# A change to a kernel

A Trainium2 kernel in raw Bass for eight cores. Each change is traced through the code before it is run; then its result is given, and at the end why.

## The inputs

From the reference program:

~~~python
D_MODEL = 1024
BATCH = 8
SEQ = 2048
DEPTH = 1
DEC_BATCH = 128
DEC_SEQ = 8
MIX_WIDTH = D_MODEL
GLA_WIDTH = MIX_WIDTH // 2
CONV_CH = MIX_WIDTH - GLA_WIDTH
GLA_HEADS = 4
GLA_DV = GLA_WIDTH // GLA_HEADS
GLA_DK = GLA_DV // 2
GLA_KW = GLA_HEADS * GLA_DK
GATE_RANK = 16
GATE_NORM = 16.0
GLA_CHUNK = 16
CONV_K = 3
D_FF = 4 * D_MODEL
N_MOD = 6
EPS = 1e-6
IN_SIZES = (GLA_KW, GLA_KW, GLA_WIDTH, GATE_RANK, GLA_WIDTH, CONV_CH, CONV_CH, CONV_CH)
D_IN_PROJ = 2 * GLA_KW + 2 * GLA_WIDTH + GATE_RANK + 3 * CONV_CH
def setup_inputs(seed: int = 0) -> dict:
    key = jax.random.key(seed)
    ks = jax.random.split(key, 24)
    nrm = lambda k, s, sc: jax.random.normal(k, s, jnp.float32) * sc
    return {
        "x_prompt": nrm(ks[0], (BATCH, SEQ, D_MODEL), 1.0),
        "x_sample": nrm(ks[1], (DEC_BATCH, DEC_SEQ, D_MODEL), 1.0),
        "state_gla": nrm(ks[2], (DEPTH, DEC_BATCH, GLA_HEADS, GLA_DK, GLA_DV), 0.3),
        "state_conv": nrm(ks[3], (DEPTH, DEC_BATCH, CONV_K - 1, CONV_CH), 1.0),
        "c_prompt": nrm(ks[4], (BATCH, D_MODEL), 1.0),
        "c_sample": nrm(ks[5], (DEC_BATCH, D_MODEL), 1.0),
        "w_ada": nrm(ks[6], (DEPTH, D_MODEL, N_MOD * D_MODEL), 0.5 * D_MODEL ** -0.5),
        "b_ada": nrm(ks[7], (DEPTH, N_MOD * D_MODEL), 0.02),
        "norm1_g": 1.0 + nrm(ks[8], (DEPTH, D_MODEL), 0.02),
        "w_in": nrm(ks[9], (DEPTH, D_MODEL, D_IN_PROJ), D_MODEL ** -0.5),
        "w_gate_up": nrm(ks[10], (DEPTH, GATE_RANK, GLA_KW), GATE_RANK ** -0.5),
        "b_gate": nrm(ks[11], (DEPTH, GLA_KW), 0.02),
        "gla_norm_g": 1.0 + nrm(ks[12], (DEPTH, GLA_WIDTH), 0.02),
        "w_conv": nrm(ks[13], (DEPTH, CONV_K, CONV_CH), CONV_K ** -0.5),
        "w_out": nrm(ks[14], (DEPTH, MIX_WIDTH, D_MODEL), MIX_WIDTH ** -0.5),
        "norm2_g": 1.0 + nrm(ks[15], (DEPTH, D_MODEL), 0.02),
        "w_up": nrm(ks[16], (DEPTH, D_MODEL, D_FF), D_MODEL ** -0.5),
        "w_down": nrm(ks[17], (DEPTH, D_FF, D_MODEL), D_FF ** -0.5),
        "final_g": 1.0 + nrm(ks[18], (D_MODEL,), 0.02),
    }
~~~

## The kernel

This version passes the check below. Parts that the changes do not touch are left out, as marked.

~~~python
from contextlib import ExitStack
import numpy as np
import ml_dtypes
import concourse.bass as bass
import concourse.mybir as mybir
from concourse.bass_utils import run_bass_kernel_spmd
F32 = mybir.dt.float32
BF16 = mybir.dt.bfloat16
AF = mybir.ActivationFunctionType
ALU = mybir.AluOpType
EPS = 1e-6
NCORES = 8
D = 1024
DIN = 3088
DFF = 4096
NE = 8
ESZ = DFF // NE
NT = 17
LAST = NT - 1
NX = 5
NB = 4
SPOS = 9
LAG = 3
NBLK = 9
NU = NBLK * NE
DT = NT + 4
VECS = (1, 0, 2, 4, 3, 5)
VEC_SLOT = {0: 0, 1: 1, 3: 2, 4: 3}
ADA_SLOT = (0, 1, 2, 0, 1, 2, 1, 2, 0, 1, 2, 0)
ADA_USE = [ADA_SLOT[:j + 1].count(ADA_SLOT[j]) for j in range(12)]
MOD_AT = {6: 6, 7: 7, 8: 9, 9: 8, 10: 10, 12: 11}
def V(apobj, dims):
    return bass.AP(apobj.tensor, apobj.offset, [list(apobj.ap[0])] + [list(d) for d in dims])
C_BG, C_WC, C_NG, C_GG, C_BA, C_EP, C_ES, C_SMT = 0, 2, 14, 30, 34, 82, 210, 338
NCF = 354
CB_ID, CB_MP, CB_MS, CB_SP, CB_SS = 0, 128, 256, 384, 640
NCB = 896
# ... lines 38 to 50 left out
    cb[:, CB_MS:CB_MS + 128] = (s <= t) & (s // 8 == t // 8)
    cb[:, CB_SP:CB_SP + 256] = (np.arange(256)[None, :] % 128 != 0)
    cb[:, CB_SS:CB_SS + 256] = (np.arange(256)[None, :] % 8 != 0)
    return cf, cb.astype(ml_dtypes.bfloat16)
def row_of(i):
    return i if i < SPOS else i - 1
def block_tiles(b):
    return [j for j in (2 * b, 2 * b + 1) if j < NT]
SEL_IN = {5: (10, 0), 6: (10, 1), 7: (11, 0), 8: (11, 1)}
def evac_after(u):
    d = u - LAG
    return d // NE if d >= 0 and d % NE == NE - 1 else None
def norms_in(u):
    b, e = u // NE, u % NE
    first, second = (2, 6) if b else (6, 7)
    if e in (first, second) and b + 1 < NBLK:
        j = 2 * (b + 1) + (e == second)
        if j < NT:
            return [NT + j]
    return []
def x_slot(n):
    return n if n < 7 else (n - 7) % NX
def x_use(n):
    return len([m for m in range(n + 1) if x_slot(m) == x_slot(n)])
def late_outs(k):
    return {5: (0, 1, None), 6: (2, 3, 4)}.get(k, (k - 2 if k > 6 else None, None, None))
def pe_order():
    yield "bT", 0
    yield "bT", 1
    yield "mod", 0
    yield "bT", 2
    yield "bT", 3
    yield "mod", 1
    yield "vpart", 0
    yield "mod", 2
    yield "vpart", 1
    yield "mod", 3
    yield "vpart", 2
    yield "vpart", 3
    yield "bgu", 0
    yield "bgu", 1
    for m in range(4):
        yield "bqk", m
    yield "r", 0
    yield "r", 1
    yield "att", 0
    yield "r", 2
    yield "r", 3
    yield "bH", 0
    yield "o", 0
    yield "kv", 0
    for c in (1, 2, 3):
        yield "bH", c
    yield "att", 1
    yield "oT", 0
    yield "T", 4
    yield "bC", 0
    yield "o", 1
    yield "kv", 1
    for c in (1, 2, 3):
        yield "bC", c
    yield "att", 2
    yield "oT", 1
    for k in range(NB, NT):
        head, mid, end = late_outs(k)
        yield "gz", k
        yield "H", k
        if head is not None:
            yield "out", head
        if k > NB:
            yield "att", k - 1
            yield "C", k
        yield "gu", k
        yield "v", k
        if k == NB:
            yield "o", 2
            yield "kv", 2
            yield "mod", 4
            yield "bB", 0
            yield "bB", 1
            yield "mod", 5
            yield "bB", 2
            yield "att", 3
# ... lines 134 to 155 left out
        if k in MOD_AT:
            yield "mod", MOD_AT[k]
        if k == NB:
            yield "B", k
# ... lines 160 to 180 left out
    yield "oT", LAST
    yield "up", 4
    yield "out", LAST
    yield "down", 0
    yield "down", 1
    for u in range(5, NU + LAG):
        if u < NU:
            yield "up", u
            for n in norms_in(u):
                if n < DT:
                    yield "T", n
        if u in SEL_IN:
            yield "sel", SEL_IN[u]
        yield "down", u - LAG
def vparts(q):
    return {0: [(-1, (0,)), (0, (0,)), (1, (0,)), (2, (0,))],
            1: [(-1, (1,)), (0, (1,)), (1, (1,)), (2, (1,)), (3, (0, 1))]}.get(q, [(j, (q,)) for j in range(-1, NB)])
def block_size(u):
    return 128 * len(block_tiles(u // NE))
def fills_of(u):
    return 4 * block_size(u) // 512
BANK = {"gz": 0, "gu": 0, "mod": 0, "v": 1, "oT": 1, "C": 2, "r": 3,
        "att": 4, "o": 4, "qk": 5, "kT": 5, "kv": 5, "B": 6, "T": 7, "H": 7}
UPS = (0, 1, 6, 7)
FIRST = (2, 3, 6, 7, 0)
def bank_uses():
    used, fills = {}, [0] * 8
    ring = [0]
    ring_first = [0]
    def use(key, bank):
        fills[bank] += 1
        used[key] = (bank, fills[bank])
    def next_up():
        ring[0] += 1
        return UPS[(ring[0] - 1) % 4]
    for what, i in pe_order():
        if what == "vpart":
            for j, quarters in vparts(i):
                if 0 in quarters:
                    use(("bgz", 0) if j < 0 else ("v", j), (2, 3, 1, 4, 5)[j + 1])
        elif what == "bgu":
            use((what, i), 6 + i)
        elif what in ("bqk", "bH", "bC", "bB") or (what == "r" and i < NB) or (what == "mod" and i in (4, 5)):
            use((what, i), FIRST[ring_first[0] % 5])
            ring_first[0] += 1
        elif what == "mod" and i < 4:
            use(("mod", i), 0)
        elif what == "bT":
            if i == NB - 1:
                for q in range(4):
                    use(("bT", q), 4 + q)
        elif what == "T":
            bank = 7 if i != NT else 2
            if i > NT + 1:
                bank = next_up()
            use(("T", i), bank)
        elif what == "sel":
            use(("sel", i), next_up() if i[0] >= 10 else {(4, 1): 3, (5, 1): 6}.get(i, 0))
        elif what == "out":
            use(("out", i, 0), 3 if i in (1, 3) else 2)
            use(("out", i, 1), 2 if i in (1, 3) else 3)
        elif what == "att":
            use(("kT", i), 5)
            use(("att", i), 4)
        elif what == "kvs":
            use((what, i), 0 if i == 6 else (5, 1)[i % 2])
        elif what == "up":
            for f in range(fills_of(i)):
                use(("up", i, f), next_up())
        elif what == "down":
            if i % NE == 0:
                for t in range(len(block_tiles(i // NE))):
                    for half in range(2):
# ... lines 254 to 257 left out
def build_program():
    nc = bass.Bass("TRN2", target_bir_lowering=False)
    def din(name, shape, dt=F32):
        return nc.dram_tensor(name, list(shape), dt, kind="ExternalInput").ap()
    def dout(name, shape):
        return nc.dram_tensor(name, list(shape), F32, kind="ExternalOutput").ap()
# ... lines 264 to 285 left out
    x1d = nc.dram_tensor("x1_spill", [NT * 128, D], F32, kind="Internal").ap()
    U = bank_uses()
    with ExitStack() as es:
        E = es.enter_context
        def sb(name, shape, dt=F32):
            return E(nc.sbuf_tensor(name, list(shape), dt))
        def sem(name):
            return E(nc.semaphore(name))
        wmix = sb("wmix", [128, 4224 + 5 * 4096 + 8192], BF16)
        wpre = sb("wpre", [128, 6 * 4096], BF16)
        late = sb("late", [128, 4096])
        w_vg = wmix[:, 0:4224].rearrange("p (k n) -> p k n", k=8)
        mix_chunk = [wmix[:, 4224 + 4096 * i:4224 + 4096 * (i + 1)] for i in range(7)]
        w_H, w_C, w_r, w_B, w_qk = [mix_chunk[i].rearrange("p (k n) -> p k n", k=8) for i in range(5)]
# ... lines 300 to 318 left out
        G = [sb("G_p", [128, D]), sb("G_s", [128, D])]
# ... lines 320 to 367 left out
        ss4 = sb("ss4", [128, 12])
        epsb = sb("epsb", [128, 1])
        eps_ap = epsb[:, 0:1]
        def flat(t):
            return t[:, :, :].rearrange("p a b -> p (a b)")
        aT = [flat(hT[0]), flat(hT[1]), flat(za).bitcast(BF16), flat(zb).bitcast(BF16), flat(hin).bitcast(BF16)]
        pb = [E(nc.psum_tensor(f"pb{i}", [128, 512], F32)) for i in range(8)]
        pbb = [p[:, :].bitcast(BF16) for p in pb]
        ident_b = cst_b[:, CB_ID:CB_ID + 128]
        in_cst, in_cst2, in_cT, in_brow, in_us = sem("in_cst"), sem("in_cst2"), sem("in_cT"), sem("in_b_row"), sem("in_u_s")
        in_ada = [sem(f"in_ada{i}") for i in range(3)]
        in_vg = [sem(f"in_w_vg{i}") for i in range(2)]
        in_H, in_C, in_r, in_B, in_qk = [sem(f"in_w_{n}") for n in ("H", "C", "r", "B", "qk")]
        in_wo = sem("in_w_out")
        in_up = [sem(f"in_up{e}") for e in range(NE)]
        in_dn = [sem(f"in_dn{e}") for e in range(NE)]
        in_x = [sem(f"in_x{i}") for i in range(NX + 2)]
        in_xfirst = [sem(f"in_xfirst{i}") for i in range(NB + 1)]
        out_x = [sem(f"out_x{i}") for i in range(NX + 2)]
        in_sg, in_fg = sem("in_sg"), sem("in_fg")
        out_gs, out_cs, out_cp, out_gp = sem("out_glas"), sem("out_convs"), sem("out_convp"), sem("out_glap")
        full = [sem(f"bank_full{i}") for i in range(8)]
        free = [sem(f"bank_free{i}") for i in range(8)]
        cleared, nbg_neg, c_exp, c_sig, c_silu = [sem(n) for n in ("cleared", "nbg_neg", "c_exp", "c_sig", "c_silu")]
        modpost, qm_clear = sem("modpost"), sem("qm_clear")
        tap_c, tap_b, z_first = sem("tap_c"), sem("tap_b"), sem("z_first")
        sq_done, ln_done, rstd_ready, mod_s = sem("sq_done"), sem("ln_done"), sem("rstd_ready"), sem("mod_s")
        xn_ready, xn_read = sem("xn_ready"), sem("xn_read")
        er_exp, er_ln, er_sig, srr_ready = sem("er_exp"), sem("er_ln"), sem("er_sig"), sem("srr_ready")
        z_a, z_b, z_ab, z_c, z_ready, u_shift, u_state = [sem(n) for n in ("z_a", "z_b", "z_ab", "z_c", "z_ready", "u_shift", "u_state")]
        el_ready, cum_ready, eq_ready, ek_ready = sem("el_ready"), sem("cum_ready"), sem("eq_ready"), sem("ek_ready")
        qin_ready = sem("qin_ready")
        qm_ready, qm_read, km_ready, sg_cast, sg_ready = [sem(n) for n in ("qm_ready", "qm_read", "km_ready", "sg_cast", "sg_ready")]
        o_sq, o_ln, o_rstd = sem("o_sq"), sem("o_ln"), sem("o_rstd")
        S_cast, T_ready = sem("S_cast"), sem("T_ready")
        x1_added, y_added, f_sq, f_ln, f_rstd, fin_done = [sem(n) for n in ("x1_added", "y_added", "f_sq", "f_ln", "f_rstd", "fin_done")]
        relu_done = sem("relu_done")
        y_last, f_half = sem("y_last"), sem("f_half")
        in_T, h2_ready, h2_scaled = [sem(f"in_T{i}") for i in range(2)], sem("h2_ready"), sem("h2_scaled")
        block = E(nc.Block())
        CONSTS_IN = 16 * 3
        def mod_bc(slot):
            return V(modT[:, slot, 0, 1:2], [[17, 8], [1, 16], [0, 8]])
        def by_seq(v):
            return v.rearrange("p (k s t) -> p k s t", k=8, s=16)
        def part(i):
            return slice(128 * i, 128 * (i + 1))
        def h_dst(n, kc):
            if n < NB:
                return hTb[:, kc, part(n)]
            if n < NT:
                return hT[n % 2][:, kc, :]
            j = n - NT
            return h2T[(j // 2) % 2][:, kc, (j % 2) * 128:(j % 2 + 1) * 128]
        def v_of(i):
            return v_b4[:, 512 * i:512 * (i + 1)] if i < NB else v_bf[i % 2]
        def sr_of(i):
            return f5[:, 512 * i:512 * (i + 1)] if i < NB else sr[i % 2]
        def er_of(i):
            return flat(hin) if i < NB and i % 2 else er[:, :]
        def mix_of(i, kc):
            return mixTb[:, kc, part(i)] if i < NB else mixT[i % 2][:, kc, :]
        def qin_of(i, hh):
            return qinb[hh][:, :, part(i)] if i < NB else qinz[hh]
        def kin_of(i):
            return kinb[:, :, part(i)] if i < NB else kin
        def eq_last(i, c):
            t = 512 * c + 128 * i + 127
            return eqb[:, t:t + 1] if i < NB else eq[i % 2][:, c, 127:128]
        def gates(i):
            return 1 if i < NB else i - NB + 2
        def qins(i):
            return 2 * (i - NB + 1)
        def conv_no(i):
            return i - NB + 1
        U_SHIFTS = LAST - NB + 1
        def h2_tile(j):
            return h2T[(j // 2) % 2][:, :, (j % 2) * 128:(j % 2 + 1) * 128]
        def transposed(n):
            return in_T[n % 2], 16 * len([m for m in range(DT, n + 1) if m % 2 == n % 2])
        def h2_count(j):
            return len([m for m in range(DT - NT, j + 1) if m != SPOS])
        RELU = {}
        FILLS = [(u, f) for u in range(NU) for f in range(fills_of(u))]
        for u, f in FILLS:
            RELU[u, f] = len(RELU) + 1
        def tensor_program(pe):
            def filled(key):
                pe.wait_ge(full[U[key][0]], U[key][1])
            def emptied(key):
                pe.wait_ge(free[U[key][0]], U[key][1])
            def take(key):
                b, n = U[key]
                if n > 1:
                    pe.wait_ge(free[b], n - 1)
                return b
            def group(b, out, lhsT, rhs, nk, signal=True):
                for kc in range(nk):
                    m = pe.matmul(out, lhsT=lhsT(kc), rhs=rhs(kc), start=(kc == 0), stop=(kc == nk - 1))
                if signal:
                    m.then_inc(full[b], 1)
            def by_feature(key, w, h):
                b = take(key)
                for j in range(4):
                    group(b, pb[b][:, j * 128:(j + 1) * 128], lambda kc: w[:, kc, j * 128:(j + 1) * 128],
                          lambda kc: h[:, kc, :], 8, j == 3)
            for what, i in pe_order():
                if what == "mod":
                    b = take(("mod", i))
                    pe.wait_ge(c_silu, 1)
                    a = ada[ADA_SLOT[i]]
# ... lines 479 to 482 left out
                                  lambda kc: scT[:, kc, :], 8, h == 3)
                    else:
                        group(b, pb[b][0:17, 0:512], lambda kc: scT[:, kc, :], lambda kc: a[:, kc, :], 8)
                elif what == "sel":
                    j, g = i
                    b = take(("sel", i))
                    emptied(("mod", j))
                    pe.wait_ge(in_brow, 64 if j >= 10 else 32)
                    esel = cst_f[0:18, C_EP:C_EP + 128] if g == 0 else cst_f[0:18, C_ES:C_ES + 128]
                    pe.matmul(pb[b][:, :], lhsT=esel, rhs=modc[j % 2][:, :], start=True, stop=True).then_inc(full[b], 1)
                elif what == "bT":
                    pe.wait_ge(in_cst, CONSTS_IN)
                    pe.wait_ge(xn_ready, i + 1)
                    for kc in range(8):
                        c0 = (kc % 2) * 512 + i * 128
                        t = pe.transpose(out=pbb[4 + kc // 2][:, c0:c0 + 128], in_=xn[i % 2][:, kc * 128:(kc + 1) * 128], identity=ident_b)
                        if i == NB - 1 and kc % 2:
                            t.then_inc(full[4 + kc // 2], 1)
                    if i < NB - 1:
                        t.then_inc(xn_read, 1)
                elif what == "T":
                    b = take(("T", i))
                    pe.wait_ge(in_cst, CONSTS_IN)
                    pe.wait_ge(xn_ready, i + 1)
                    for kc in range(8):
                        t = pe.transpose(out=pbb[b][:, kc * 128:(kc + 1) * 128], in_=xn[i % 2][:, kc * 128:(kc + 1) * 128],
                                         identity=ident_b)
                    t.then_inc(full[b], 1)
                elif what == "gz":
                    b = take(("gz", i))
                    pe.wait_ge(in_vg[1], 16)
                    if i == SPOS:
                        pe.wait_ge(mod_s, 1)
                    else:
                        emptied(("T", i))
                    group(b, pb[b][0:16, 0:128], lambda kc: w_vg[:, kc, 512:528], lambda kc: hT[i % 2][:, kc, :], 8)
                elif what == "vpart":
                    pe.wait_ge(in_vg[i // 2], 16)
                    emptied(("bT", i))
                    for j, quarters in vparts(i):
                        key = ("bgz", 0) if j < 0 else ("v", j)
                        b = take(key) if 0 in quarters else U[key][0]
                        for q in quarters:
                            for kc in (2 * q, 2 * q + 1):
                                if j < 0:
                                    m = pe.matmul(pb[b][0:16, :], lhsT=w_vg[:, kc, 512:528], rhs=hTb[:, kc, :], start=(kc == 0), stop=(kc == 7))
                                else:
                                    m = pe.matmul(pb[b][:, :], lhsT=h_dst(j, kc), rhs=w_vg[:, kc, 0:512], start=(kc == 0), stop=(kc == 7))
                        if i == 3:
                            m.then_inc(full[b], 1)
                elif what == "bgu":
                    b = take((what, i))
                    emptied(("bgz", 0))
                    pe.wait_ge(in_cst, CONSTS_IN)
                    pe.matmul(pb[b][:, :], lhsT=wg_sb[0:16, i * 128:(i + 1) * 128], rhs=gzb, start=True, stop=True).then_inc(full[b], 1)
                elif what in ("bqk", "bH", "bC", "bB"):
                    w, arrived = {"bqk": (w_qk, in_qk), "bH": (w_H, in_H), "bC": (w_C, in_C), "bB": (w_B, in_B)}[what]
                    pe.wait_ge(arrived, 16)
                    b = take((what, i))
                    group(b, pb[b][:, :], lambda kc: w[:, kc, i * 128:(i + 1) * 128], lambda kc: hTb[:, kc, :], 8)
                elif what == "H":
                    pe.wait_ge(in_H, 16)
                    by_feature(("H", i), w_H, hT[i % 2])
                elif what == "C":
                    pe.wait_ge(in_C, 16)
                    by_feature(("C", i), w_C, hT[i % 2])
                elif what == "B":
                    pe.wait_ge(in_B, 16)
                    by_feature(("B", i), w_B, hT[i % 2])
                elif what == "qk":
                    pe.wait_ge(in_qk, 16)
                    by_feature(("qk", i), w_qk, hT[i % 2])
                elif what == "gu":
                    b = take(("gu", i))
                    for c in range(2):
                        m = pe.matmul(pb[b][:, 128 + c * 128:256 + c * 128], lhsT=wg_sb[0:16, c * 128:(c + 1) * 128],
                                      rhs=gz_sb, start=True, stop=True)
                    m.then_inc(full[b], 1)
                elif what == "v":
                    b = take(("v", i))
                    group(b, pb[b][:, :], lambda kc: h_dst(i, kc), lambda kc: w_vg[:, kc, 0:512], 8)
                elif what == "r":
                    b = take(("r", i))
                    pe.wait_ge(in_r, 16)
                    group(b, pb[b][:, :], lambda kc: h_dst(i, kc), lambda kc: w_r[:, kc, :], 8)
                elif what == "att":
                    b = take(("kT", i))
# ... lines 570 to 579 left out
                    for h in range(4):
                        m = pe.matmul(pb[b][:, h * 128:(h + 1) * 128], lhsT=kin_of(i)[:, h // 2, :], rhs=qin_of(i, h % 2)[:, h // 2, :],
                                      start=True, stop=True)
                    m.then_inc(full[b], 1)
                elif what == "o":
# ... lines 585 to 591 left out
                    for h in range(4):
                        ocol = pb[b][:, h * 128:(h + 1) * 128]
                        m = pe.matmul(ocol, lhsT=attm[:, h, :], rhs=v_of(i)[:, h * 128:(h + 1) * 128], start=True, stop=False)
                        if i != SPOS:
                            m = pe.matmul(ocol, lhsT=qin_of(i, h % 2)[:, h // 2, :], rhs=S_bf[:, h // 2, :], start=False, stop=True)
                        else:
                            pe.wait_ge(qm_ready, h + 1)
# ... lines 599 to 603 left out
                elif what == "kv":
                    emptied(("kT", i))
                    b = take(("kv", i))
                    for h in range(4):
                        c, hh = h // 2, h % 2
                        m = pe.matmul(pb[b][hh * 64:(hh + 1) * 64, c * 128:(c + 1) * 128], lhsT=kin_tok[:, h * 64:(h + 1) * 64],
                                      rhs=v_of(i)[:, h * 128:(h + 1) * 128], start=True, stop=True)
                    m.then_inc(full[b], 1)
                elif what == "kvs":
                    b = take((what, i))
                    for q in (2 * i, 2 * i + 1):
                        pe.wait_ge(km_ready, q + 1)
                        for h in range(4):
                            c, hh = h // 2, h % 2
                            c0 = (q % 2) * 256 + c * 128
                            m = pe.matmul(pb[b][hh * 64:(hh + 1) * 64, c0:c0 + 128], lhsT=km[:, q % 8, h * 64:(h + 1) * 64],
                                          rhs=v_of(SPOS)[:, h * 128:(h + 1) * 128], start=True, stop=True)
                    m.then_inc(full[b], 1)
                elif what == "oT":
# ... lines 623 to 634 left out
                elif what == "up":
                    b8, e = i // NE, i % NE
                    T = block_size(i)
# ... lines 638 to 645 left out
                        if b8 == SPOS // 2:
                            pe.wait_ge(mod_s, 2)
                    per = 512 // T
                    for f in range(fills_of(i)):
                        b = take(("up", i, f))
                        for q in range(per):
                            fc = f * per + q
                            group(b, pb[b][:, q * T:(q + 1) * T], lambda kc: wup_sb[e][:, kc, fc * 128:(fc + 1) * 128],
                                  lambda kc: h2T[b8 % 2][:, kc, 0:T], 8, q == per - 1)
                elif what == "down":
                    b8, e = i // NE, i % NE
                    T = block_size(i)
                    if b8 == 0:
                        pe.wait_ge(in_dn[e], 16)
                    for f in range(fills_of(i)):
                        emptied(("up", i, f))
                    parts = [(i, t, half) for t in range(len(block_tiles(b8))) for half in range(2)]
                    if i == NU - 2:
                        parts = [(i, 0, 0)]
                    elif i == NU - 1:
                        parts = [(i, 0, 0), (i - 1, 0, 1), (i, 0, 1)]
                    for u, t, half in parts:
                        e = u % NE
                        key = ("down", b8, t, half)
                        b = take(key) if e == 0 else U[key][0]
                        for kc in range(4):
                            m = pe.matmul(pb[b][:, :], lhsT=aT[u % 5][:, kc * T + t * 128:kc * T + t * 128 + 128],
                                          rhs=wdn_sb[e][:, kc, half * 512:(half + 1) * 512],
                                          start=(e == 0 and kc == 0), stop=(e == NE - 1 and kc == 3))
                        if e == NE - 1:
                            m.then_inc(full[b], 1)
        def act_order():
            yield "silu", 0
            for n in range(4):
                yield "sq", n
            yield "bT", 1
            yield "bT", 3
            yield "sq", 4
            yield "bgz", 0
            yield "v", 0
            yield "bgu", 0
            yield "v", 1
            yield "bln", 0
            yield "v", 2
            yield "beq", 0
            yield "v", 3
            yield "r", 0
            yield "r", 1
            yield "kT", 0
            yield "r", 2
            yield "r", 3
            yield "bH", 0
            yield "bH", 1
            yield "o", 0
            yield "bH", 2
            yield "bH", 3
            yield "kT", 1
            yield "oT", 0
            yield "o", 1
            yield "kT", 2
            yield "oT", 1
            for k in range(NB, NT):
                if k > NB:
                    yield "oT", k - 2
                yield "gz", k
                yield "H", k
                if k == SPOS:
                    yield "sg_cast", 0
                if k == LAST:
                    yield "sq", NT + 1
                if k > NB:
                    yield "kT", k - 1
                yield "gu", k
# ... lines 719 to 760 left out
        def scalar_program(act):
            def filled(key):
                act.wait_ge(full[U[key][0]], U[key][1])
            def emptied(key):
                act.wait_ge(free[U[key][0]], U[key][1])
            fins = 0
            for what, i in act_order():
# ... lines 768 to 776 left out
                    filled(("sel", i))
                    b = U["sel", i][0]
                    if j == 10 and g == 0:
                        emptied(("out", LAST, 0))
                        emptied(("out", LAST, 1))
                    act.activation(out=G[g][:, (j % 2) * 512:(j % 2 + 1) * 512], in_=pb[b][:, :], func=AF.Copy).then_inc(free[b], 1)
                elif what == "sg_cast":
                    act.wait_ge(in_sg, 16)
                    for g in range(4):
                        act.activation(out=Ssbf[:, 4 * g:4 * g + 4, :, :], in_=sg[:, 4 * g:4 * g + 4, :, :], func=AF.Copy).then_inc(sg_cast, 1)
                elif what == "sq":
                    c = 3 * (i % 2)
                    if i <= NB:
                        act.wait_ge(in_xfirst[i], 16)
                    else:
                        act.wait_ge(in_x[x_slot(i)], 16 * (x_use(i) - (x_slot(i) <= NB)))
                    if i == 0:
                        act.wait_ge(cleared, 1)
                    elif i == NB + 1:
                        filled(("bT", 3))
                    elif 1 < i < NB + 1:
                        act.wait_ge(xn_read, i - 1)
                    elif i >= DT + 2:
                        act.wait_ge(*transposed(i - 2))
                    elif i > 1:
                        filled(("T", i - 2))
                    act.activation(out=xn[i % 2][:, :], in_=xr[x_slot(i)], func=AF.Square, accum_out=ss[:, c:c + 1]).then_inc(sq_done, 1)
                    act.wait_ge(sq_done, i + 1)
                    act.activation(out=ss[:, c + 1:c + 2], in_=ss[:, c:c + 1], func=AF.Ln, scale=1.0 / D, bias=eps_ap).then_inc(ln_done, 1)
                    act.wait_ge(ln_done, i + 1)
                    act.activation(out=ss[:, c + 2:c + 3], in_=ss[:, c + 1:c + 2], func=AF.Exp, scale=-0.5).then_inc(rstd_ready, 1)
                elif what == "bT":
                    b = U["bT", i][0]
                    act.wait_ge(modpost, 2 * i + 2)
                    emptied(("mod", i))
                    filled(("bT", i))
                    for kc in (2 * i, 2 * i + 1):
                        a = act.activation(out=hTb[:, kc, :], in_=pbb[b][:, (kc % 2) * 512:(kc % 2 + 1) * 512], func=AF.Identity,
                                           scale=modT[:, 0, kc, 0:1], bias=modT[:, 1, kc, 0:1])
                    a.then_inc(free[b], 1)
                elif what == "bgz":
                    filled((what, i))
                    b = U[what, i][0]
                    act.activation(out=gzb, in_=pb[b][0:16, :], func=AF.Copy).then_inc(free[b], 1)
                elif what == "bgu":
                    act.wait_ge(nbg_neg, 1)
                    for c in range(2):
                        filled(("bgu", c))
                        b = U["bgu", c][0]
                        act.activation(out=elb[:, 512 * c:512 * (c + 1)], in_=pb[b][:, :], func=AF.Exp,
                                       scale=-1.0, bias=nbg[:, c:c + 1]).then_inc(free[b], 1)
                elif what == "bln":
                    emptied(("bgu", 0))
                    emptied(("bgu", 1))
                    act.activation(out=elb, in_=elb, func=AF.Ln, bias=1.0).then_inc(el_ready, 1)
                elif what == "beq":
                    act.wait_ge(cum_ready, 1)
                    act.activation(out=eqb, in_=cumb, func=AF.Exp, scale=-1.0 / 16).then_inc(eq_ready, 1)
                    act.activation(out=ekb, in_=cumb, func=AF.Exp, scale=1.0 / 16).then_inc(ek_ready, 1)
                elif what == "km":
                    emptied(("kT", SPOS))
                    if i == 0:
                        act.wait_ge(x1_added, 2 * SPOS)
                        act.wait_ge(in_cst2, 32)
                    if i >= 4:
                        filled(("kvs", i - 4))
                    for q in (2 * i, 2 * i + 1):
                        act.activation(out=km[:, q % 8, :], in_=kin_tok, func=AF.Copy,
                                       scale=cst_f[:, C_SMT + q:C_SMT + q + 1]).then_inc(km_ready, 1)
                elif what == "bH":
                    filled((what, i))
                    b = U[what, i][0]
                    act.activation(out=z_b4[:, i, :], in_=pb[b][:, :], func=AF.Copy).then_inc(free[b], 1)
                elif what == "gz":
                    filled(("gz", i))
                    act.activation(out=gz_sb, in_=pb[0][0:16, 0:128], func=AF.Copy).then_inc(free[0], 1)
# ... lines 853 to 926 left out
                elif what == "relu":
                    for f in range(fills_of(i)):
# ... lines 929 to 936 left out
                        else:
                            emptied(("up", *FILLS[n - 3]))
                        act.activation(out=rl[(n - 1) % 2], in_=pb[b][:, :], func=AF.Relu).then_inc(relu_done, 1)
                elif what == "fin" and i == LAST:
                    x = xr[x_slot(NT + i)]
                    act.wait_ge(fin_done, LAST - 1)
                    act.wait_ge(y_added, 2 * LAST + 1)
                    act.activation(out=xn[0][:, 0:512], in_=x[:, 0:512], func=AF.Square, scale=1.0 / 32, accum_out=ss[:, 0:1]).then_inc(f_sq, 1)
                    act.wait_ge(f_sq, LAST + 1)
                    act.activation(out=ss[:, 1:2], in_=ss[:, 0:1], func=AF.Identity, bias=eps_ap).then_inc(f_half, 1)
                    act.wait_ge(y_last, 1)
                    act.activation(out=xn[0][:, 512:1024], in_=x[:, 512:1024], func=AF.Square, scale=1.0 / 32, accum_out=ss[:, 2:3]).then_inc(f_sq, 1)
                    act.wait_ge(f_sq, LAST + 2)
                    act.wait_ge(f_half, 1)
                    act.activation(out=ssf[:, 1:2], in_=ss[:, 2:3], func=AF.Ln, bias=ss[:, 1:2]).then_inc(f_ln, 1)
                    act.wait_ge(f_ln, LAST + 1)
                    act.activation(out=ssf[:, 2:3], in_=ssf[:, 1:2], func=AF.Exp, scale=-0.5).then_inc(f_rstd, 1)
                elif what == "fin":
                    c = 3 * (i % 2)
                    x = xr[x_slot(NT + i)]
                    last = max(n for n in range(NT, min(NT + 2 * (i // 2) + 4, 2 * NT)) if n % 2 == 0)
                    if last < DT:
                        filled(("T", last))
                    else:
                        act.wait_ge(*transposed(last))
                    act.wait_ge(y_added, 2 * (i + 1))
                    if i >= 2:
                        act.wait_ge(fin_done, i - 1)
                    act.activation(out=xn[0][:, :], in_=x, func=AF.Square, accum_out=ssf[:, c:c + 1]).then_inc(f_sq, 1)
                    act.wait_ge(f_sq, i + 1)
                    act.activation(out=ssf[:, c + 1:c + 2], in_=ssf[:, c:c + 1], func=AF.Ln, scale=1.0 / D, bias=eps_ap).then_inc(f_ln, 1)
                    act.wait_ge(f_ln, i + 1)
                    act.activation(out=ssf[:, c + 2:c + 3], in_=ssf[:, c + 1:c + 2], func=AF.Exp, scale=-0.5).then_inc(f_rstd, 1)
        def dve_order():
            yield "silu", 0
            yield "xn", 0
            yield "xn", 1
            yield "xn", 2
            yield "xn", 3
            for q in range(4):
                yield "modc", q
                yield "modpost", q
                if q % 2 == 0:
                    yield "bT", q
            yield "xn", 4
            yield "bscan", 0
            for m in range(4):
                yield "bqk", m
            yield "r", 0
            yield "r", 1
            yield "att", 0
            yield "r", 2
            yield "r", 3
            yield "S", 0
            yield "og", 0
            yield "att", 1
            yield "T", 4
            yield "bC", 0
            yield "bC", 1
            yield "S", 1
            yield "bC", 2
            yield "og", 1
            yield "bC", 3
            yield "att", 2
            for c in range(4):
                yield "bz", c
            for k in range(NB, NT):
                head, mid, end = late_outs(k)
                if k == NB:
                    yield "scan", k
                    yield "S", 2
                    yield "modc", 4
                    yield "bB", 0
                    yield "og", 2
                    yield "bB", 1
                    yield "modc", 5
                    yield "bB", 2
                    yield "att", 3
                    yield "bB", 3
# ... lines 1016 to 1088 left out
        def vector_program(dve):
            def filled(key):
                dve.wait_ge(full[U[key][0]], U[key][1])
            def emptied(key):
                dve.wait_ge(free[U[key][0]], U[key][1])
            tmp_read = [None, None]
            def take_tmp(half):
                if tmp_read[half]:
                    dve.wait_ge(*tmp_read[half])
            for what, i in dve_order():
# ... lines 1099 to 1105 left out
                elif what == "modc":
                    filled(("mod", i))
                    b = U["mod", i][0]
                    if i < 4:
                        for v in range(2):
# ... lines 1111 to 1122 left out
                elif what == "modpost":
                    slot, kcs, last = (0, slice(2 * i, 2 * i + 2), i) if i < 4 else (2, slice(0, 8), 7)
                    n = kcs.stop - kcs.start
                    c0 = C_NG + slot * 4 + kcs.start
                    emptied(("mod", last))
                    if i == 4:
                        emptied(("mod", last - 1))
                    dve.tensor_scalar(out=modT[:, slot, kcs, :], in0=modT[:, slot, kcs, :], scalar1=1.0, scalar2=None,
                                      op0=ALU.add).then_inc(modpost, 1)
# ... lines 1132 to 1139 left out
                elif what == "T" and i >= DT:
                    dve.wait_ge(modpost, 10)
                    for j in (8, 9):
                        emptied(("mod", j))
                    dve.wait_ge(*transposed(i))
                    if i == NT + SPOS:
                        for half in range(2):
                            take_tmp(half)
                            tmp_read[half] = (mod_s, 2)
                        dve.tensor_tensor(out=by_seq(tmpG[:, :]), in0=h2_tile(SPOS).rearrange("p k (s t) -> p k s t", s=16), in1=mod_bc(2),
                                          op=ALU.mult).then_inc(h2_scaled, 1)
                    else:
                        for kc in range(8):
                            d = dve.tensor_scalar(out=h_dst(i, kc), in0=h_dst(i, kc), scalar1=modT[:, 2, kc, 0:1],
                                                  scalar2=modT[:, 3, kc, 0:1], op0=ALU.mult, op1=ALU.add)
                        d.then_inc(h2_ready, 1)
                elif what == "T":
                    b = U["T", i][0]
                    dve.wait_ge(modpost, 8 if i < NT else 10)
                    for j in (2, 3):
                        emptied(("mod", j if i < NT else 6 + j))
                    if i > NT + 3:
                        filled(("up", NE * ((i - NT) // 2 - 2) + NE - 1, 1))
                    filled(("T", i))
                    sc, sh = (0, 1) if i < NT else (2, 3)
                    if i in (SPOS, NT + SPOS):
                        for half in range(2):
                            take_tmp(half)
                            tmp_read[half] = (mod_s, 1 if i < NT else 2)
                        dve.tensor_tensor(out=by_seq(tmpG[:, :]), in0=by_seq(pbb[b]), in1=mod_bc(sc), op=ALU.mult).then_inc(free[b], 1)
                    else:
                        for kc in range(8):
                            d = dve.tensor_scalar(out=h_dst(i, kc), in0=pbb[b][:, kc * 128:(kc + 1) * 128], scalar1=modT[:, sc, kc, 0:1],
                                                  scalar2=modT[:, sh, kc, 0:1], op0=ALU.mult, op1=ALU.add)
                        d.then_inc(free[b], 1)
                elif what == "bT":
                    b = U["bT", i][0]
                    dve.wait_ge(modpost, 2 * i + 2)
                    emptied(("mod", i))
                    filled(("bT", i))
                    for kc in (2 * i, 2 * i + 1):
                        d = dve.tensor_scalar(out=hTb[:, kc, :], in0=pbb[b][:, (kc % 2) * 512:(kc % 2 + 1) * 512], scalar1=modT[:, 0, kc, 0:1],
                                              scalar2=modT[:, 1, kc, 0:1], op0=ALU.mult, op1=ALU.add)
                    d.then_inc(free[b], 1)
                elif what == "bscan":
                    dve.wait_ge(el_ready, 1)
                    dve.wait_ge(in_cst2, 32)
                    for q in range(4):
                        d = dve.tensor_tensor_scan(out=cumb[:, 256 * q:256 * (q + 1)], data0=cst_b[:, CB_SP:CB_SP + 256],
                                                   data1=elb[:, 256 * q:256 * (q + 1)], initial=0.0, op0=ALU.mult, op1=ALU.add)
                    d.then_inc(cum_ready, 1)
                elif what == "bqk":
                    filled((what, i))
                    b = U[what, i][0]
                    c = i % 2
                    if i < 2:
                        dve.wait_ge(eq_ready, 1)
                        dve.wait_ge(cleared, 7)
                        for hh in range(2):
                            ps = slice(hh * 64, (hh + 1) * 64)
                            d = dve.scalar_tensor_tensor(out=qinb[hh][ps, c, :], in0=pb[b][ps, :], scalar=0.125,
                                                         in1=eqb[ps, 512 * c:512 * (c + 1)], op0=ALU.mult, op1=ALU.mult)
                        d.then_inc(free[b], 1)
                    else:
                        dve.wait_ge(ek_ready, 1)
                        dve.tensor_tensor(out=kinb[:, c, :], in0=pb[b][:, :], in1=ekb[:, 512 * c:512 * (c + 1)], op=ALU.mult).then_inc(free[b], 1)
                elif what == "bC":
                    filled((what, i))
                    emptied(("bH", i))
                    b = U[what, i][0]
                    dve.tensor_tensor(out=u_b4[:, i, :], in0=pb[b][:, :], in1=z_b4[:, i, :], op=ALU.mult).then_inc(free[b], 1)
                elif what == "bz":
                    dve.wait_ge(tap_c, i + 1)
                    dve.scalar_tensor_tensor(out=z_b4[:, i, 1:512], in0=u_b4[:, i, 0:511], scalar=wc[:, 1, i:i + 1], in1=z_b4[:, i, 1:512],
                                             op0=ALU.mult, op1=ALU.add).then_inc(tap_b, 1)
                    dve.wait_ge(tap_b, i + 1)
                    dve.scalar_tensor_tensor(out=z_b4[:, i, 2:512], in0=u_b4[:, i, 0:510], scalar=wc[:, 0, i:i + 1], in1=z_b4[:, i, 2:512],
# ... lines 1217 to 1311 left out
                elif what == "sqr":
                    T = block_size(i)
                    for f in range(fills_of(i)):
                        b = U["up", i, f][0]
                        n = RELU[i, f]
                        dve.wait_ge(relu_done, n)
                        dve.scalar_tensor_tensor(out=aT[i % 5][:, f * 512:(f + 1) * 512], in0=pb[b][:, :], scalar=0.0,
                                                 in1=rl[(n - 1) % 2], op0=ALU.max, op1=ALU.mult).then_inc(free[b], 1)
# ... lines 1320 to 1412 left out
        def gpsimd_program(pool):
            def filled(key):
                pool.wait_ge(full[U[key][0]], U[key][1])
            def emptied(key):
                pool.wait_ge(free[U[key][0]], U[key][1])
            def load_ada(j):
                if j == 8:
                    filled(("out", NB - 1, 1))
                elif j >= 3:
                    filled(("mod", max(m for m in range(j) if ADA_SLOT[m] == ADA_SLOT[j])))
                pool.dma_start(out=pre_chunk[ADA_SLOT[j]], in_=w_ada[j]).then_inc(in_ada[ADA_SLOT[j]], 16)
            for what, i in pool_order():
# ... lines 1425 to 1537 left out
                elif what == "load":
# ... lines 1539 to 1543 left out
                    elif i == ("up", 3):
                        filled(("mod", 11))
                    elif i in (("dn", 0), ("dn", 1)):
                        filled(("mod", 9 + e))
                    elif i == ("up", 4):
                        filled(("H", LAST))
# ... lines 1550 to 1574 left out
            def filled(key):
                sp.wait_ge(full[U[key][0]], U[key][1])
            def emptied(key):
                sp.wait_ge(free[U[key][0]], U[key][1])
# ... lines 1579 to 1591 left out
            def store_x1(j):
                sp.wait_ge(x1_added, 2 * (j + 1))
                sp.dma_start(out=x1d[j * 128:(j + 1) * 128, :], in_=xr[x_slot(j)]).then_inc(out_x[x_slot(j)], 16)
            def transpose(n):
                sp.wait_ge(xn_ready, n + 1)
                filled(("up", NE * ((n - NT) // 2 - 2) + NE - 1, 1))
                sp.dma_start_transpose(out=h2_tile(n - NT), in_=xn[n % 2][:, :]).then_inc(in_T[n % 2], 16)
            def load_brow(j):
                sp.dma_start(out=modc[j % 2][17:18, :], in_=b_row[:, j * 512:(j + 1) * 512]).then_inc(in_brow, 16)
# ... lines 1601 to 1672 left out
_CACHE = {}
# ... lines 1674 to 1728 left out
~~~

## The check

Each version is built for the chip and then run in the instruction-level simulator with its race detector on. The run must end, and the outputs must be finite and agree with the reference within bounds. A version can fail by a data race, a semaphore race, a deadlock, NaN or inf, wrong values, a read of memory that it has not written, or a refusal by the build. The simulator fills memory that was never written with NaN and refuses most reads of bytes that still belong to an earlier tile.

## Change 1, to the kernel above

~~~diff
--- before.py
+++ after.py
@@ -84,6 +84,7 @@
     yield "vpart", 0
     yield "mod", 2
     yield "vpart", 1
+    yield "warm", 40
     yield "mod", 3
     yield "vpart", 2
     yield "vpart", 3
@@ -214,6 +215,8 @@
         ring[0] += 1
         return UPS[(ring[0] - 1) % 4]
     for what, i in pe_order():
+        if what == "warm":
+            continue
         if what == "vpart":
             for j, quarters in vparts(i):
                 if 0 in quarters:
@@ -401,7 +404,7 @@
         o_sq, o_ln, o_rstd = sem("o_sq"), sem("o_ln"), sem("o_rstd")
         S_cast, T_ready = sem("S_cast"), sem("T_ready")
         x1_added, y_added, f_sq, f_ln, f_rstd, fin_done = [sem(n) for n in ("x1_added", "y_added", "f_sq", "f_ln", "f_rstd", "fin_done")]
-        relu_done = sem("relu_done")
+        relu_done, bT_half = sem("relu_done"), sem("bT_half")
         y_last, f_half = sem("y_last"), sem("f_half")
         in_T, h2_ready, h2_scaled = [sem(f"in_T{i}") for i in range(2)], sem("h2_ready"), sem("h2_scaled")
         block = E(nc.Block())
@@ -516,7 +519,12 @@
                     else:
                         emptied(("T", i))
                     group(b, pb[b][0:16, 0:128], lambda kc: w_vg[:, kc, 512:528], lambda kc: hT[i % 2][:, kc, :], 8)
+                elif what == "warm":
+                    for n in range(i):
+                        pe.matmul(pb[0][:, 256:512], lhsT=h_dst(0, 0), rhs=w_vg[:, 0, 0:256], start=True, stop=True)
                 elif what == "vpart":
+                    if i == 3:
+                        pe.wait_ge(bT_half, 1)
                     pe.wait_ge(in_vg[i // 2], 16)
                     emptied(("bT", i))
                     for j, quarters in vparts(i):
@@ -810,10 +818,10 @@
                     act.wait_ge(modpost, 2 * i + 2)
                     emptied(("mod", i))
                     filled(("bT", i))
-                    for kc in (2 * i, 2 * i + 1):
+                    for kc in (2 * i, 2 * i + 1) if i < 3 else (6,):
                         a = act.activation(out=hTb[:, kc, :], in_=pbb[b][:, (kc % 2) * 512:(kc % 2 + 1) * 512], func=AF.Identity,
                                            scale=modT[:, 0, kc, 0:1], bias=modT[:, 1, kc, 0:1])
-                    a.then_inc(free[b], 1)
+                    a.then_inc(free[b] if i < 3 else bT_half, 1)
                 elif what == "bgz":
                     filled((what, i))
                     b = U[what, i][0]
@@ -976,7 +984,7 @@
             for q in range(4):
                 yield "modc", q
                 yield "modpost", q
-                if q % 2 == 0:
+                if q != 1:
                     yield "bT", q
             yield "xn", 4
             yield "bscan", 0
@@ -1177,7 +1185,7 @@
                     dve.wait_ge(modpost, 2 * i + 2)
                     emptied(("mod", i))
                     filled(("bT", i))
-                    for kc in (2 * i, 2 * i + 1):
+                    for kc in (2 * i, 2 * i + 1) if i < 3 else (7,):
                         d = dve.tensor_scalar(out=hTb[:, kc, :], in0=pbb[b][:, (kc % 2) * 512:(kc % 2 + 1) * 512], scalar1=modT[:, 0, kc, 0:1],
                                               scalar2=modT[:, 1, kc, 0:1], op0=ALU.mult, op1=ALU.add)
                     d.then_inc(free[b], 1)
~~~

### Trace

1. Hunks in order.
   - `pe_order`: `"warm", 40` after `"vpart", 1`, before `"mod", 3`.
   - `bank_uses`: `warm` is skipped, so it has no fill number.
   - Semaphores: `bT_half` is new.
   - PE: `warm` issues 40 matmuls into `pb[0][:, 256:512]`; `vpart` 3 waits `bT_half` >= 1.
   - ACT `bT` 3: only kc 6, increments `bT_half`.
   - `dve_order`: `bT` for q = 0, 2, 3.
   - DVE `bT` 3: only kc 7, increments `free[7]`.

2. Operands of `warm`. `h_dst(0, 0)` is `hTb[:, 0, 0:128]`, and `w_vg[:, 0, 0:256]` is the moving side; both are BF16 in SBUF, with 256 fp32 output columns in one bank. Are they written? DVE `bT` 0 writes kc 0 and 1 and increments `free[4]`; `vpart` 0 waits `emptied(("bT", 0))`. `vpart` 0 also waits `in_vg[0]` >= 16, which covers kc 0 of `w_vg`. PE issued both waits earlier, so the operands are present. The shapes are legal.

3. Counting on bank 0. `use(("mod", i), 0)` gives mod 0 to 3 the fills 1 to 4. `warm` neither waits nor increments, and `take(("mod", 3))` still waits `free[0]` >= 3. No count moves.

4. Accumulation bits. Each warm matmul has `start=True`, which clears the bits of bank 0 in all four quadrants. Is a group open there? mod 2 has ended with stop on PE before `vpart` 1, and mod 3 starts its own groups afterwards. The Trainium skill's PSUM page says the clear touches bits, not data, so the mod 2 results stay in place. Nothing visible uses the warm columns as data, and the next user of bank 0 overwrites what it names.

5. Who touches bank 0 while `warm` runs? PE order is bT 3, mod 1, vpart 0, mod 2, vpart 1, warm, mod 3. The reader of mod 2 is DVE `modc` 2: `filled(("mod", i))`, `b = U["mod", i][0]`, which is bank 0, fill 3. Its read ends with `free[0]` reaching 3. Does any PE wait before `warm` require `free[0]` >= 3?
   - mod 2: `take` waits `free[0]` >= 2.
   - vpart 0: `in_vg[0]`, `free[4]` >= 1, plus takes on its banks.
   - vpart 1: `in_vg[0]` (1 // 2 = 0), `emptied(("bT", 1))` = `free[5]` >= 1, and the take of ("v", 3) in bank 5, again `free[5]` >= 1.
   - warm: none.

   The only wait for `free[0]` >= 3 is in mod 3, after `warm`.

6. Does `free[5]` >= 1 imply it indirectly? ACT `bT` 1 increments it after `modpost` >= 4, `emptied(("mod", 1))` and `filled(("bT", 1))`. DVE order is modc 0, modpost 0, bT 0, modc 1, modpost 1, modc 2. So `modpost` = 4 comes after modpost 1 and before `modc` 2. DVE may be in `modc` 2 when ACT frees bank 5, and nothing later on the chain names mod 2. Hence `warm` (PE writes to bank 0, all partitions) and `modc` 2 (DVE reads of bank 0) are unordered. The exact columns of mod 2 lie partly in left-out lines, so byte overlap cannot be stated; it may well be disjoint from 256:512. The bank is shared in any case, and the PSUM page says a TensorE write and a VectorE read in one bank and quadrant collide even at disjoint columns. The 12 matmuls of `vpart` 1 give `modc` 2 time in practice, but no order. This stays open as a bank conflict.

7. `bT` 3 split. kc 6 and 7 both give bank 4 + 3 = 7: ACT reads `pbb[7][:, 0:512]`, DVE reads `pbb[7][:, 512:1024]`, both over 128 partitions. ACT waits `modpost` >= 8, `emptied(("mod", 3))`, `filled(("bT", 3))`; DVE waits the same three. Does either wait for the other? ACT increments `bT_half`, which only PE waits on in the printed lines; DVE increments `free[7]`, which ACT does not await in `bT`. Both become ready at the same moment, right after modpost 3, each for a 512-element read. The PSUM page lists ScalarE read against VectorE read of one bank and quadrant as a collision, disjoint columns included. In the version before, ACT alone read bank 7, DVE taking banks 4 and 6. Here two engines read bank 7 together with nothing between them.

8. Is `free[7]` now raised too early for reuse? DVE raises it while ACT may still be reading kc 6. The next printed user of bank 7 is `bgu` 1 (`6 + i`), which follows `vpart` 3 on PE, and `vpart` 3 waits `bT_half` >= 1. The engine-attached increment fires at completion, so the overwrite follows both reads.

9. `hTb` bytes. `vpart` 3 reads kc 6 and 7 (quarter 3): kc 6 is covered by `bT_half`, kc 7 by `emptied(("bT", 3))`. Later PE readers of `hTb` follow on the same queue. kc 6 and 7 are disjoint rows of the free dimension, so the two writes do not overlap.

10. Deadlock. mod 3 precedes `vpart` 3 on PE; DVE reaches modc 3, modpost 3, bT 3 without needing `vpart` 3; ACT `bT` 3 needs only modpost 8, mod 3 and bT 3. `xn` 4 after it on DVE is not needed by any of these. No cycle appears. `bT_half` has one increment and one wait, so it cannot be met ambiguously. `free[7]` still gets one increment for that fill.

11. Weighing. Values, counts, liveness and operand legality close. Two places remain, both of one kind: `warm` writing bank 0 against `modc` 2's read, and ACT with DVE in bank 7 during `bT` 3. Neither has an ordering semaphore, and the second starts on both engines at nearly the same time. Byte-wise the second pair is only reads and the first may be disjoint, so a byte-granular checker would pass it; that is the main doubt. The forecast is a PSUM bank conflict, with the unsignalled write to bank 0 the most exposed to a detector that compares banks.

Verdict before the run: it fails with a data race (chance of passing: 36 in 100).

### Result

The version failed with a data race.

~~~text
PsumBankConflict: PSUM bank conflict (core 0): DVE READ(pb0) and the earlier PE WRITE(pb0) both use PSUM bank 0, partitions 0-31, and nothing orders them: the earlier instruction is PE instruction #155 and engine DVE is only synchronized with PE instructions through #136.
Prior Instruction I-222 :  PE Matmult out=[dt.float32@pb0_set+256:[[512, 128], [1, 256]]] in=[dt.bfloat16@wmix_set:[[32896, 128], [1, 256]], dt.bfloat16@h2T_set:[[4096, 128], [1, 128]]] start_tensor_calc=True stop_tensor_calc=True tile_size=(128, 128) tile_position=(0, 0) 
Current Instruction I-9562 : DVE TensorTensor out=[dt.float32@modT_set+68:[[544, 128], [1, 34]]] in=[dt.float32@pb0_set:[[512, 128], [32, 2], [1, 17]], dt.float32@cst_f_set+38:[[354, 128], [1, 2], [0, 17]]] op=AluOpType.add 
~~~

## Trying a fix

Steps 5 and 6 found it: warm's write at pb0+256, PE #155, against modc 2's read (modT+68, kc 4), with DVE synchronized only through #136. Warm must wait free[0] for mod 2. Step 7's unordered pair in bank 7 is the same slip, so DVE must wait bT_half.

~~~diff
--- before.py
+++ after.py
@@ -521,4 +521,5 @@
                     group(b, pb[b][0:16, 0:128], lambda kc: w_vg[:, kc, 512:528], lambda kc: hT[i % 2][:, kc, :], 8)
                 elif what == "warm":
+                    emptied(("mod", 2))
                     for n in range(i):
                         pe.matmul(pb[0][:, 256:512], lhsT=h_dst(0, 0), rhs=w_vg[:, 0, 0:256], start=True, stop=True)
@@ -1186,4 +1187,6 @@
                     emptied(("mod", i))
                     filled(("bT", i))
+                    if i == 3:
+                        dve.wait_ge(bT_half, 1)
                     for kc in (2 * i, 2 * i + 1) if i < 3 else (7,):
                         d = dve.tensor_scalar(out=hTb[:, kc, :], in0=pbb[b][:, (kc % 2) * 512:(kc % 2 + 1) * 512], scalar1=modT[:, 0, kc, 0:1],
~~~

With free[0] >= 3 ahead of warm, its writes follow modc 2, and mod 3's full signal puts them before modc 3. In bank 7 the ACT read ends before the DVE read. No count changes. Neither wait closes a cycle: modc 2 needs only mod 2, and ACT bT 3 needs modpost 8, which DVE reaches earlier. What remains is a hidden conflict resting on left-out lines. Chance of passing: 90 in 100.

The patched version passed the check.

The run confirms the wait for `free[0]` >= 3; the version was not run on a chip. The patch cures the conflict. No run tested the bank 7 wait alone, so its need by the check is unproven; it gives up the overlap of ACT and DVE in `bT` 3. In the forecast, "modc 2 needs only mod 2" is too narrow: DVE first passes `bT` 0, with `filled(("bT", i))`.

## Why change 1 failed

Between two engines the check compares PSUM by bank and partitions, not by bytes: disjoint columns do not excuse an unordered pair. Before the change, the `take` in `mod` 3 separated the read of `modc` 2 from the next write to bank 0.

On a chip the result can be spoiled when the two overlap in time: the Trainium skill's PSUM page says a TensorE write against a VectorE read in one bank and quadrant raises `PSUM_COLLISION` and spoils data.

The trace in hindsight. The forecast was right. Step 5 decided it, by finding no PE wait for `free[0]` >= 3 before `warm`, and step 6 closed the indirect route through `free[5]`. Both hold.

The result settles the doubt in steps 6 and 11 about the first pair: in the reported read the columns, 0 to 48, are disjoint from 256 to 511, and the check still objects. Step 6 had to leave the `mod` 2 columns open because those lines are left out. Step 2's claim that `in_vg[0]` covers kc 0 rests on a left-out load.

The second suspect, in step 7, never came to a message: the check stopped at bank 0, and the patched version orders the two reads of bank 7. So whether the check refuses two reads of one bank is not shown. The PSUM page counts such reads as a collision.

To carry over. When filler matmuls are added in a PSUM bank that other results use, check that waits, direct or through a chain, put the first filler after the latest access by another engine to that bank and the same 32-partition quadrants, and the last filler before the next such access; unused columns of the same bank give no protection.
